# A change to a kernel

A Trainium2 kernel in Tile for eight cores. Each change is traced through the code before it is run; then its result is given, and at the end why.

## The inputs

From the reference program:

~~~python
D_MODEL = 1024
BATCH = 1
SEQ = 512
DEPTH = 1
FOX_HEADS = 8
FOX_HEAD_DIM = 64
FOX_WIDTH = FOX_HEADS * FOX_HEAD_DIM
Q_BLOCK = 128
SSD_HEADS = 8
SSD_HEAD_DIM = 64
SSD_WIDTH = SSD_HEADS * SSD_HEAD_DIM
SSD_GROUPS = 2
SSD_STATE = 64
SSD_CONV = 4
SSD_CHUNK = 128
SSD_CONV_DIM = SSD_WIDTH + 2 * SSD_GROUPS * SSD_STATE
S5_GROUP = 16
S5_WIDTH = 512
S5_GROUPS = S5_WIDTH // S5_GROUP
S5_STATE = 64
D_FF = 2816
FFN_CONV = 3
N_BRANCH = 3
BRANCH_WIDTH = 512
ALPHA = (2 * DEPTH) ** 0.25
BETA = (8 * DEPTH) ** -0.25
LN_EPS = 1e-5
RMS_EPS = 1e-5
D_IN_PROJ = 3 * FOX_WIDTH + FOX_HEADS + SSD_WIDTH + SSD_CONV_DIM + SSD_HEADS + S5_WIDTH + N_BRANCH * D_MODEL
kernel_name = "fox_ssd_s5_gated_hybrid_deepnorm"
_first_inputs = setup_float32
_narrow_inputs = setup_float32
~~~

The reference program's inputs, by name, type and shape, before any split over the cores:

~~~text
x: bfloat16 [1, 512, 1024]
w_in: bfloat16 [1, 1024, 6416]
fox_f_bias: bfloat16 [1, 8]
ssd_conv_w: bfloat16 [1, 4, 768]
ssd_conv_b: bfloat16 [1, 768]
ssd_dt_bias: bfloat16 [1, 8]
ssd_a_log: bfloat16 [1, 8]
ssd_d: bfloat16 [1, 8]
ssd_norm_w: bfloat16 [1, 512]
s5_a_re: bfloat16 [1, 32, 64]
s5_a_im: bfloat16 [1, 32, 64]
s5_b_re: bfloat16 [1, 32, 64, 16]
s5_b_im: bfloat16 [1, 32, 64, 16]
s5_c_re: bfloat16 [1, 32, 16, 64]
s5_c_im: bfloat16 [1, 32, 16, 64]
s5_log_step: bfloat16 [1, 32]
s5_d: bfloat16 [1, 512]
s5_w_glu: bfloat16 [1, 512, 512]
s5_b_glu: bfloat16 [1, 512]
w_branch: bfloat16 [1, 3, 512, 1024]
b_gate: bfloat16 [1, 3, 1024]
w_out: bfloat16 [1, 1024, 1024]
ln1_g: bfloat16 [1, 1024]
ln1_b: bfloat16 [1, 1024]
ffn_w_up: bfloat16 [1, 1024, 5632]
ffn_conv_w: bfloat16 [1, 3, 5632]
ffn_conv_b: bfloat16 [1, 5632]
ffn_w_down: bfloat16 [1, 2816, 1024]
ln2_g: bfloat16 [1, 1024]
ln2_b: bfloat16 [1, 1024]
~~~

## The kernel

This version passes the check below.

~~~python
import math
import ml_dtypes
import numpy as np
import concourse.bass as bass
from concourse import mybir
F32 = mybir.dt.float32
BF = mybir.dt.bfloat16
A = mybir.AluOpType
AF = mybir.ActivationFunctionType
AX = mybir.AxisListType
ALL8 = ("core_a", "core_b", "hbm")
GROUPS = [list(range(8))]
O_Q, O_K, O_V, O_F, O_Z, O_X, O_DT, O_U, O_G = 0, 512, 1024, 1536, 1544, 2056, 2824, 2832, 3344
DFF = 2816
ALPHA = 2.0 ** 0.25
MAGIC = 12582912.0
def input_shard_spec():
    return {
        "fox_f_bias": (None, ALL8),
        "ssd_dt_bias": (None, ALL8),
        "ssd_a_log": (None, ALL8),
        "ssd_d": (None, ALL8),
        "s5_a_re": (None, ALL8, None),
        "s5_a_im": (None, ALL8, None),
        "s5_b_re": (None, ALL8, None, None),
        "s5_b_im": (None, ALL8, None, None),
        "s5_c_re": (None, ALL8, None, None),
        "s5_c_im": (None, ALL8, None, None),
        "s5_log_step": (None, ALL8),
        "s5_d": (None, ALL8),
        "b_gate": (None, None, ALL8),
    }
def _const_table():
    p = np.arange(128)
    ident = np.eye(128, dtype=np.float32)
    mask_t = np.where(p[None, :] < p[:, None], -1e30, 0.0)
    mask_q = np.where(p[None, :] > p[:, None], 1e30, 0.0)
    half = np.where((p[:, None] // 64) == (p[None, :] // 64), 1.0, 0.0)[:, ::64]
    dvec = np.tile(np.arange(9), (128, 1))
    cvec = np.tile(np.arange(64), (128, 1))
    sgn = np.where(p < 64, 1.0, -1.0)[:, None]
    gmask = np.stack([(p // 16 == g) for g in range(4)], 1)
    cols = [ident, mask_t, mask_q, dvec, cvec, sgn, -sgn, gmask, half]
    offs, o = [], 0
    for c in cols:
        offs.append((o, o + c.shape[1]))
        o += c.shape[1]
    return np.concatenate(cols, 1).astype(ml_dtypes.bfloat16), offs
def kernel(tc, ins, outs):
    nc = tc.nc
    V, S, G, T, Y = nc.vector, nc.scalar, nc.gpsimd, nc.tensor, nc.sync
    out = outs[0][0]
    x, w_in = ins["x"][0], ins["w_in"][0]
    pid = nc.partition_id()
    table, offs = _const_table()
    ctab = nc.inline_tensor(table, name="ctab")
    import contextlib
    st = contextlib.ExitStack()
    ET = mybir.EngineType
    with st:
        st.enter_context(tc.manual_schedule(engines={ET.PE, ET.Activation, ET.DVE, ET.Pool}))
        sb = st.enter_context(tc.sbuf_pool(name="sb", bufs=1))
        pp = st.enter_context(tc.psum_pool(name="pp", bufs=8))
        W32 = {"cum", "cfb", "ab", "th", "th2", "zt", "sz", "yg", "yr", "ax", "ax1",
               "yr2", "angt", "ang", "bt1", "bt2", "ct1", "ct2", "r1", "r2", "gs", "g1", "h1", "h2", "sinc", "sp", "am",
               "y1", "y2", "e0", "e1", "e2", "e3", "tsb", "w_fdr", "lg0", "lg1", "lg2", "lg3", "sg0", "sg1", "sg2",
               "fs00", "fs01", "fs10", "fs11", "fs20", "fs21"}
        W16 = {"mt0", "mt1", "mt2", "mt3", "pb0", "pb1", "pb2", "pb3", "pts0", "pts1", "pts2", "pts3", "xh1", "xh2", "sq",
               "mg0", "mg1", "mg2", "x1t", "ob", "vT", "eya", "eyb", "xbb", "tgl", "eyc", "fv2", "fg2"}
        TAGS = {"xs": "big_a", "ro": "big_a", "ncm": "big_b", "rx": "big_b"}
        def tl(shape, dt, name):
            if name in W32:
                return sb.tile(shape, dt, name=name, tag="w32", bufs=14)
            if name in W16:
                return sb.tile(shape, dt, name=name, tag="w16", bufs=8)
            if name in TAGS:
                return sb.tile(shape, dt, name=name, tag=TAGS[name])
            return sb.tile(shape, dt, name=name)
        rot = [0]
        def bank(i, dt=F32, n=512):
            return pp.tile([128, n], dt, name="bk", tag=f"b{i}", bufs=1)
        def ps(dt=F32, n=512):
            rot[0] += 1
            return bank((rot[0] - 1) % 6, dt, n)
        xs = tl([128, 4, 1024], BF, "xs")
        xr = x.rearrange("(b p) d -> p b d", p=128)
        ct = tl([128, table.shape[1]], BF, "ct")
        ls = tl([128, 4], BF, "ls")
        sar = tl([4, 2, 2, 64], BF, "sar")
        b1 = tl([128, 4, 16], BF, "b1")
        cn1 = tl([64, 2, 64], BF, "cn1")
        w3 = w_in.rearrange("(k p) c -> p k c", p=128)
        w_fd = tl([128, 8, 2], BF, "w_fd")
        wall = sb.tile([128, 7, 8, 128], BF, name="wall", tag="big16a")
        w_uc, w_xb, w_qk, w_vz = [wall[:, i] for i in range(4)]
        w_g = [wall[:, 4 + r] for r in range(3)]
        grp = pid // 4
        colb = tl([128, 17], BF, "colb")
        cbb = tl([128, 2], BF, "cbb")
        nwq = tl([128, 4], BF, "nwq")
        bgl = tl([1, 512], BF, "bgl")
        cw = ins["ssd_conv_w"][0].rearrange("k c -> c k")
        one = lambda n: ins[n][0].rearrange("(c o) -> c o", o=1)
        def wcol(q, dst, off, n=64):
            q.dma_start(out=dst, in_=w3[:, :, bass.ds(off, n)])
        V.memset(colb[:], 0.0)
        V.memset(cbb[:], 0.0)
        with nc.allow_non_contiguous_dma(reason="small parameters"):
            S.dma_start(out=ct[:], in_=ctab[:, :])
            G.dma_start(out=ls[:], in_=ins["s5_log_step"][0].partition_broadcast(128))
            Y.dma_start(out=xs[:, 0, :], in_=xr[:, 0, :])
            Y.dma_start(out=xs[:, 1, :], in_=xr[:, 1, :])
            for i, nm in enumerate(("s5_a_re", "s5_a_im")):
                S.dma_start(out=sar[:, i], in_=ins[nm][0].unsqueeze(1).to_broadcast([4, 2, 64]))
            for i, off in enumerate((O_F, O_DT)):
                S.dma_start(out=w_fd[:, :, i:i + 1], in_=w3[:, :, bass.ds(off + pid, 1)])
            G.dma_start(out=colb[0:64, 0:1], in_=ins["fox_f_bias"][0].partition_broadcast(64))
            G.dma_start(out=colb[64:128, 0:1], in_=ins["ssd_dt_bias"][0].partition_broadcast(64))
            Y.dma_start(out=xs[:, 2, :], in_=xr[:, 2, :])
            Y.dma_start(out=xs[:, 3, :], in_=xr[:, 3, :])
            G.dma_start(out=colb[:, 1:2], in_=ins["ssd_a_log"][0].partition_broadcast(128))
            G.dma_start(out=colb[64:128, 13:17], in_=cw[bass.ds(640 + grp * 64, 64), :])
            G.dma_start(out=colb[0:64, 9:13], in_=cw[bass.ds(pid * 64, 64), :])
            G.dma_start(out=colb[64:128, 9:13], in_=cw[bass.ds(512 + grp * 64, 64), :])
            wcol(Y, w_uc[:, :, 0:64], O_U + pid * 64)
            wcol(Y, w_uc[:, :, 64:128], O_X + 640 + grp * 64)
            wcol(Y, w_xb[:, :, 0:64], O_X + pid * 64)
            wcol(Y, w_xb[:, :, 64:128], O_X + 512 + grp * 64)
            for i, nm in enumerate(("s5_b_re", "s5_b_im")):
                G.dma_start(out=b1[64 * i:64 * i + 64], in_=ins[nm][0].rearrange("g n h -> n g h"))
            cbc = ins["ssd_conv_b"][0].rearrange("(c o) -> c o", o=1)
            G.dma_start(out=cbb[0:64, 1:2], in_=cbc[bass.ds(640 + grp * 64, 64), :])
            G.dma_start(out=cbb[0:64, 0:1], in_=cbc[bass.ds(pid * 64, 64), :])
            G.dma_start(out=cbb[64:128, 0:1], in_=cbc[bass.ds(512 + grp * 64, 64), :])
            wcol(Y, w_vz[:, :, 0:64], O_V + pid * 64)
            wcol(Y, w_vz[:, :, 64:128], O_Z + pid * 64)
            wcol(Y, w_qk[:, :, 0:64], O_Q + pid * 64)
            wcol(Y, w_qk[:, :, 64:128], O_K + pid * 64)
            for i, nm in enumerate(("s5_c_re", "s5_c_im")):
                Y.dma_start(out=cn1[:, i, :], in_=ins[nm][0].rearrange("g h n -> (g h) n"))
            G.dma_start(out=colb[0:64, 5:6], in_=one("s5_d"))
            G.dma_start(out=colb[64:128, 2:3], in_=ins["ssd_d"][0].partition_broadcast(64))
            for r in range(3):
                wcol(Y, w_g[r], O_G + r * 1024 + pid * 128, 128)
            Y.dma_start(out=colb[:, 6:9], in_=ins["b_gate"][0].rearrange("r d -> d r"))
            Y.dma_start(out=nwq[:], in_=ins["ssd_norm_w"][0].rearrange("(q a) -> q a", a=4))
            Y.dma_start(out=bgl[:], in_=ins["s5_b_glu"][:, :])
        wge = tl([128, 4, 512], BF, "wge")
        Y.dma_start(out=wge[:], in_=ins["s5_w_glu"][0].rearrange("(q a) c -> q a c", a=4))
        wab = sb.tile([128, 3, 4, 1024], BF, name="wab", tag="big24")
        for r in (1, 0, 2):
            Y.dma_start(out=wab[:, r], in_=ins["w_branch"][0, r].rearrange("(q a) c -> q a c", a=4))
        wu = tl([128, 8, 704], BF, "wu")
        wu3 = ins["ffn_w_up"][0].rearrange("(k p) c -> p k c", p=128)
        wo = tl([128, 8, 1024], BF, "wo")
        Y.dma_start(out=wo[:], in_=ins["w_out"][0].rearrange("(k p) c -> p k c", p=128))
        xres = tl([64, 1024], BF, "xres")
        Y.dma_start(out=xres[:], in_=x[bass.ds(pid * 64, 64), :])
        lnr = tl([16, 128], BF, "lnr")
        for i, nm in enumerate(("ln1_g", "ln1_b")):
            Y.dma_start(out=lnr[8 * i:8 * i + 8], in_=ins[nm][0].rearrange("(t p) -> t p", p=128))
        MS = (128, 128, 96)
        fcr = tl([4, 2, 352], BF, "fcr")
        for h in range(2):
            Y.dma_start(out=fcr[0:3, h, :], in_=ins["ffn_conv_w"][0][:, bass.ds(DFF * h + pid * 352, 352)])
            Y.dma_start(out=fcr[3:4, h, :], in_=ins["ffn_conv_b"][:, bass.ds(DFF * h + pid * 352, 352)])
        lng = tl([128, 2, 512], BF, "lng")
        for i, nm in enumerate(("ln2_g", "ln2_b")):
            for h in range(2):
                Y.dma_start(out=lng[64 * h:64 * h + 64, i, :],
                            in_=ins[nm][0, 512 * h:512 * h + 512].partition_broadcast(64))
        wdv = ins["ffn_w_down"][0].rearrange("(r c) d -> r c d", r=8)
        wdt = [None] * 3
        def load_up(h):
            G.memset(wu[:, 0, 352 * h:352 * h + 1], 0.0)
            Y.dma_start(out=wu[:, :, 352 * h:352 * h + 352], in_=wu3[:, :, bass.ds(DFF * h + pid * 352, 352)])
        def load_down(m, lo=0, hi=None):
            nk = (8, 8, 6)[m]
            hi = nk if hi is None else hi
            if lo == 0:
                wdt[m] = sb.tile([128, nk, 1024], BF, name=f"wd{m}", tag=("big24", "big16a", "big16b")[m])
            G.memset(wdt[m][:, lo, 0:1], 0.0)
            if m < 2:
                Y.dma_start(out=wdt[m][:, lo:hi], in_=wdv[lo:hi, 128 * m:128 * m + 128].rearrange("r c d -> c r d"))
                return
            for r in range(8):
                Y.dma_start(out=wdt[m][16 * r:16 * r + 16, lo:hi],
                            in_=wdv[r, 256:352].rearrange("(p a) d -> p a d", a=6)[:, lo:hi])
        def cst(i):
            return ct[:, offs[i][0]:offs[i][1]]
        idb, mask_t, mask_q, dvec, cvec, sgnb, nsgnb, gmaskb, halfb = [cst(i) for i in range(9)]
        oneb = tl([128, 512], BF, "oneb")
        V.memset(oneb[:], 1.0)
        twos = tl([1, 64], BF, "twos")
        V.memset(twos[:], 2.0)
        def keep_warm(n):
            wps = ps()
            for _ in range(n):
                T.matmul(wps[:], lhsT=oneb[:, 0:128], rhs=oneb[:], start=True, stop=True)
        keep_warm(5)
        nhalf = tl([128, 4], F32, "nhalf")
        V.memset(nhalf[:], -0.5)
        avg = tl([128, 128], BF, "avg")
        V.memset(avg[:], 1.0 / 1024)
        eps = tl([128, 1], F32, "eps")
        V.memset(eps[:], 1e-5)
        eps4 = tl([128, 1], F32, "eps4")
        V.memset(eps4[:], 4e-5)
        onesr = tl([128, 512], F32, "onesr")
        V.memset(onesr[:], 1.0)
        ca = tl([128, 4 * 592], BF, "ca")
        V.memset(ca[:], 0.0)
        bbp = tl([128, 4 * 80], BF, "bbp")
        V.memset(bbp[:], 0.0)
        dec = tl([128, 4, 64], F32, "dec")
        hp = tl([128, 4, 64], BF, "hp")
        V.memset(hp[:, :, 0:1], 0.0)
        sg6 = tl([128, 6], F32, "sg6")
        V.tensor_copy(sg6[:], ct[:, offs[5][0]:offs[7][1]])
        sgn, nsgn, gmask = sg6[:, 0:1], sg6[:, 1:2], sg6[:, 2:6]
        xtg = sb.tile([128, 16, 512], BF, name="xtg", tag="big16b")
        xT = xtg[:, 0:8, :]
        tg = xtg[0:64, 8:16, :].rearrange("p (g y) l -> p g (y l)", g=4)
        def xt_pe(b):
            tp = ps(BF, 1024)
            for k in range(8):
                T.transpose(tp[:, k * 128:k * 128 + 128], xs[:, b, k * 128:k * 128 + 128], idb)
            return tp[:].rearrange("p (k r) -> p k r", k=8)
        def xt_copy(b, tv, whole=False):
            if whole:
                V.tensor_copy(xT[:, :, b * 128:b * 128 + 128], tv)
                return
            V.tensor_copy(xT[:, 0:4, b * 128:b * 128 + 128], tv[:, 0:4, :])
            S.copy(xT[:, 4:8, b * 128:b * 128 + 128], tv[:, 4:8, :])
        def frac(dst, src, tmp):
            V.tensor_scalar(tmp, src, MAGIC, MAGIC, op0=A.add, op1=A.subtract)
            V.tensor_tensor(dst, src, tmp, op=A.subtract)
        step = tl([128, 4], F32, "step")
        S.activation(step[:], ls[:], AF.Exp)
        tv0 = xt_pe(0)
        sps = ps(BF, 1024)
        for i in range(2):
            T.transpose(sps[:, 4 * i:4 * i + 4], sar[:, i].rearrange("g t n -> g (t n)"), idb[0:4, 0:4])
        keep_warm(1)
        tv1 = xt_pe(1)
        keep_warm(1)
        tv2 = xt_pe(2)
        keep_warm(1)
        tv3 = xt_pe(3)
        keep_warm(3)
        xt_copy(0, tv0)
        lam = tl([128, 4], F32, "lam")
        V.tensor_scalar(lam[:], sps[:, 0:4], -1e-4, None, op0=A.min)
        aim = tl([128, 4], F32, "aim")
        V.tensor_copy(aim[:], sps[:, 4:8])
        xt_copy(1, tv1)
        lr = tl([128, 4], F32, "lr")
        V.tensor_tensor(lr[:], lam[:], step[:], op=A.mult)
        turn = tl([128, 4], F32, "turn")
        tq = tl([128, 4], F32, "tq")
        V.scalar_tensor_tensor(turn[:], aim[:], 1.0 / (2 * math.pi), step[:], op0=A.mult, op1=A.mult)
        mag = tl([128, 4, 9], F32, "mag")
        tmp_m = tl([128, 4, 9], F32, "tmp_m")
        dv_b = dvec.unsqueeze(1).to_broadcast([128, 4, 9])
        V.tensor_tensor(tmp_m[:], lr[:].unsqueeze(2).to_broadcast([128, 4, 9]), dv_b, op=A.mult)
        frac(turn[:], turn[:], tq[:])
        t8 = tl([128, 4], F32, "t8")
        V.tensor_scalar(t8[:], turn[:], 8.0, None, op0=A.mult)
        xt_copy(2, tv2, True)
        S.activation(mag[:], tmp_m[:], AF.Exp)
        frac(t8[:], t8[:], tq[:])
        ang = tl([128, 2, 292], F32, "ang")
        angt = tl([128, 2, 292], F32, "angt")
        a_s = ang[:, 1, 0:36].rearrange("p (g d) -> p g d", g=4)
        a_c = ang[:, 1, 36:292].rearrange("p (g c) -> p g c", g=4)
        w_fdr = tl([128, 8, 128], BF, "w_fdr")
        def rep(i):
            S.copy(w_fdr[:, :, 64 * i:64 * i + 64], w_fd[:, :, i:i + 1].to_broadcast([128, 8, 64]))
        rep(0)
        rep(1)
        xt_copy(3, tv3, True)
        na = tl([128, 1], F32, "na")
        S.activation(na[:], colb[:, 1:2], AF.Exp)
        def proj(w):
            o = ps()
            for k in range(8):
                T.matmul(o[:], lhsT=w[:, k, :], rhs=xT[:, k, :], start=(k == 0), stop=(k == 7))
            return o
        fd = proj(w_fdr)
        V.tensor_tensor(a_s, turn[:].unsqueeze(2).to_broadcast([128, 4, 9]), dv_b, op=A.mult)
        V.tensor_tensor(a_c, t8[:].unsqueeze(2).to_broadcast([128, 4, 64]),
                        cvec.unsqueeze(1).to_broadcast([128, 4, 64]), op=A.mult)
        V.tensor_scalar(ang[:, 0, :], ang[:, 1, :], 0.25, None, op0=A.add)
        sb0 = tl([128, 1], F32, "sb0")
        V.tensor_scalar(sb0[:], colb[:, 0:1], nsgn, None, op0=A.mult)
        frac(ang[:], ang[:], angt[:])
        k4 = tl([128, 8, 4], F32, "k4")
        nre, t0, t1, den, kre, kim, t2, t3 = [k4[:, i, :] for i in range(8)]
        V.tensor_tensor(t0, lam[:], lam[:], op=A.mult)
        V.tensor_tensor(t1, aim[:], aim[:], op=A.mult)
        V.tensor_tensor(den, t0, t1, op=A.add)
        V.reciprocal(den, den)
        V.tensor_scalar(na[:], na[:], -1.0, None, op0=A.mult)
        G.tensor_copy(dec[:], mag[:, :, 8:9].to_broadcast([128, 4, 64]))
        G.memset(dec[:, :, 0:1], 0.0)
        sp = tl([128, 512], F32, "sp")
        S.activation(sp[:], fd[:], AF.Softplus, scale=nsgn, bias=sb0[:])
        uc = proj(w_uc)
        dgx = tl([128, 4, 128], BF, "dgx")
        dgc = tl([128, 4, 64], BF, "dgc")
        G.tensor_tensor(dgc[64:128], idb[64:128, 64:128].unsqueeze(1).to_broadcast([64, 4, 64]),
                        colb[64:128, 13:17].unsqueeze(2).to_broadcast([64, 4, 64]), op=A.mult)
        G.tensor_tensor(dgx[:], idb.unsqueeze(1).to_broadcast([128, 4, 128]),
                        colb[:, 9:13].unsqueeze(2).to_broadcast([128, 4, 128]), op=A.mult)
        junk = tl([1, 2], F32, "junk")
        S.activation(junk[:], nhalf[0:1, 0:2], AF.Silu)
        cs = tl([128, 2, 292], F32, "cs")
        S.activation(cs[:], ang[:], AF.Sin, scale=6.283185)
        COS, SIN = cs[:, 0, 36:292], cs[:, 1, 36:292]
        sinc = tl([128, 256], F32, "sinc")
        G.tensor_copy(sinc[0:64], SIN[64:128])
        G.tensor_copy(sinc[64:128], SIN[0:64])
        cbf = tl([128, 2], F32, "cbf")
        G.tensor_copy(cbf[:], cbb[:])
        cum = tl([128, 512], F32, "cum")
        V.tensor_tensor_scan(cum[:], onesr[:], sp[:], 0.0, op0=A.mult, op1=A.add)
        cfb = tl([128, 512], F32, "cfb")
        ab = tl([128, 512], F32, "ab")
        for h in range(2):
            sl = slice(64 * h, 64 * h + 64)
            V.tensor_scalar(cfb[sl], cum[0:64], -1.0, None, op0=A.mult)
        for h in (1, 0):
            sl = slice(64 * h, 64 * h + 64)
            V.tensor_scalar(ab[sl], cum[64:128], na[64:128], None, op0=A.mult)
        ncm = tl([128, 4, 512], F32, "ncm")
        for i in range(4):
            G.tensor_tensor(ncm[:, i, 128 * i:128 * i + 128], cfb[:, 128 * i:128 * i + 128], mask_q, op=A.add)
            if i > 0:
                G.tensor_copy(ncm[:, i, 0:128 * i], cfb[:, 0:128 * i])
        ucb = tl([128, 512], BF, "ucb")
        S.copy(ucb[:], uc[:])
        u = ucb[0:64]
        rot[0] = 0
        xb = proj(w_xb)
        xbb = tl([128, 512], BF, "xbb")
        S.copy(xbb[:], xb[:])
        def conv(lhs, src, m):
            o = ps()
            T.matmul(o[0:m, :], lhsT=lhs[:, 3, :], rhs=src, start=True, stop=False, skip_group_check=True)
            for k in (1, 2, 3):
                T.matmul(o[0:m, k:512], lhsT=lhs[:, 3 - k, :], rhs=src[:, 0:512 - k], start=False, stop=(k == 3),
                         skip_group_check=True)
            return o
        cps = ps(BF, 1024)
        T.transpose(cps[:, 0:64], cn1[:].rearrange("p t n -> p (t n)"), idb[0:64, 0:64])
        T.transpose(cps[0:64, 64:128], cn1[:, 1, :], idb[0:64, 0:64])
        T.transpose(cps[64:128, 64:128], cn1[:, 0, :], idb[0:64, 0:64])
        cc = conv(dgc[64:128], ucb[64:128], 64)
        vz = proj(w_vz)
        c2 = tl([64, 512], BF, "c2")
        bm2 = tl([64, 512], BF, "bm2")
        xs2 = tl([128, 512], BF, "xs2")
        S.activation(c2[:], cc[0:64, :], AF.Silu, bias=cbf[0:64, 1:2])
        cx = conv(dgx, xbb[:], 128)
        sz = tl([128, 512], F32, "sz")
        S.activation(sz[64:128], vz[64:128, :], AF.Silu)
        vT = tl([128, 512], BF, "vT")
        S.copy(vT[64:128], vz[0:64, :])
        b2s = tl([128, 4, 16], F32, "b2s")
        V.tensor_scalar(b2s[0:64], b1[64:128], -1.0, None, op0=A.mult)
        V.tensor_copy(b2s[64:128], b1[0:64])
        PQ = tl([128, 2, 4, 9], F32, "PQ")
        V.tensor_tensor(PQ[:], cs[:, :, 0:36].rearrange("p t (g d) -> p t g d", g=4),
                        mag[:].unsqueeze(1).to_broadcast([128, 2, 4, 9]), op=A.mult)
        p1, q1 = PQ[:, 0, :, 1], PQ[:, 1, :, 1]
        V.tensor_scalar(nre, p1, -1.0, None, op0=A.add)
        V.tensor_tensor(t1, q1, aim[:], op=A.mult)
        V.tensor_tensor(t2, q1, lam[:], op=A.mult)
        V.tensor_tensor(t0, nre, lam[:], op=A.mult)
        V.tensor_tensor(t3, nre, aim[:], op=A.mult)
        V.tensor_tensor(t0, t0, t1, op=A.add)
        V.tensor_tensor(t2, t2, t3, op=A.subtract)
        V.tensor_tensor(kre, t0, den, op=A.mult)
        V.tensor_tensor(kim, t2, den, op=A.mult)
        kre_b = kre.unsqueeze(2).to_broadcast([128, 4, 16])
        kim_b = kim.unsqueeze(2).to_broadcast([128, 4, 16])
        bb = tl([128, 2, 4, 16], F32, "bb")
        tb = tl([128, 2, 4, 16], F32, "tb")
        V.tensor_tensor(bb[:, 0], b1[:], kre_b, op=A.mult)
        V.tensor_tensor(tb[:, 0], b2s[:], kim_b, op=A.mult)
        V.tensor_tensor(bb[:, 1], b2s[:], kre_b, op=A.mult)
        V.tensor_tensor(tb[:, 1], b1[:], kim_b, op=A.mult)
        V.tensor_tensor(bb[:, 0], bb[:, 0], tb[:, 0], op=A.add)
        V.tensor_tensor(bb[:, 1], bb[:, 1], tb[:, 1], op=A.subtract)
        bad = tl([128, 8, 4, 16], BF, "bad")
        bt1 = tl([128, 8, 4, 16], F32, "bt1")
        bt2 = tl([128, 8, 4, 16], F32, "bt2")
        def dgh(ap):
            return ap.rearrange("p g d -> p d g")[:, 0:8, :].unsqueeze(3).to_broadcast([128, 8, 4, 16])
        def bgh(ap):
            return ap.unsqueeze(1).to_broadcast([128, 8, 4, 16])
        V.tensor_tensor(bt1[:], dgh(PQ[:, 0]), bgh(bb[:, 0]), op=A.mult)
        V.tensor_tensor(bt2[:], dgh(PQ[:, 1]), bgh(bb[:, 1]), op=A.mult)
        V.tensor_copy(bbp[:].rearrange("p (g x) -> p g x", x=80)[:, :, 0:16], bb[:, 0])
        V.tensor_tensor(bad[:], bt1[:], bt2[:], op=A.add)
        c12 = tl([128, 2, 64], F32, "c12")
        V.tensor_scalar(c12[:, 0], cps[:, 0:64], sgn, None, op0=A.mult)
        V.tensor_scalar(c12[:, 1], cps[:, 64:128], -1.0, None, op0=A.mult)
        ct1 = tl([128, 4, 9, 16], F32, "ct1")
        ct2 = tl([128, 4, 9, 16], F32, "ct2")
        for (dst, i) in ((ct1, 0), (ct2, 1)):
            G.tensor_tensor(dst[:], PQ[:, i].unsqueeze(3).to_broadcast([128, 4, 9, 16]),
                            c12[:, i].rearrange("p (g h) -> p g h", g=4).unsqueeze(2).to_broadcast([128, 4, 9, 16]),
                            op=A.mult)
        am = tl([128, 4, 128], F32, "am")
        G.tensor_tensor(am[:], ab[:].rearrange("p (b l) -> p b l", b=4),
                        mask_t.unsqueeze(1).to_broadcast([128, 4, 128]), op=A.add)
        tps = ps(BF, 1024)
        for d in range(8):
            T.transpose(tps[0:64, d * 128:d * 128 + 128], bad[:, d].rearrange("p g h -> p (g h)"), idb)
        qk = proj(w_qk)
        tsb = tl([64, 1024], BF, "tsb")
        S.copy(tsb[:], tps[0:64, :])
        S.activation(xs2[64:128], cx[0:64, :], AF.Silu, bias=cbf[0:64, 0:1])
        S.activation(bm2[:], cx[64:128, :], AF.Silu, bias=cbf[64:128, 0:1])
        xsd = tl([128, 512], BF, "xsd")
        G.tensor_tensor(xsd[64:128], xs2[64:128], sp[64:128], op=A.mult)
        qT = tl([64, 512], BF, "qT")
        kT = tl([64, 512], BF, "kT")
        S.activation(qT[:], qk[0:64, :], AF.Copy, scale=-0.125)
        S.copy(kT[:], qk[64:128, :])
        hb = tl([128, 4], F32, "hb")
        tgt = [tl([128, 8, 64], BF, f"tgate{r}") for r in range(3)]
        gps_ = [None] * 3
        def gate(r, lo=0, hi=8):
            if lo == 0:
                gps_[r] = bank((6, 5, 6)[r])
            for k in range(lo, hi):
                T.matmul(gps_[r][:], lhsT=w_g[r][:, k, :], rhs=xT[:, k, :], start=(k == 0), stop=(k == 7))
        def gate_t(r):
            S.activation(tgt[r][:].rearrange("p s f -> p (s f)"), gps_[r][:], AF.Tanh, scale=0.5, bias=hb[:, r:r + 1])
        rgt = [tl([128, 8, 64], BF, f"rgt{r}") for r in range(3)]
        rb = [tl([128, 4, 64], BF, f"rb{r}") for r in range(3)]
        PAT = dict(rearrange="R (p a) S f -> S (R p) a f", sizes={"a": 4})
        GPAT = dict(rearrange="R p S f -> S p R f")
        s64 = lambda ap: ap.rearrange("p (s f) -> p s f", s=8)
        cx1 = tc.collective(replica_groups=GROUPS, shared_outs=[t[:] for t in rgt + rb], sems=6)
        c = cx1.__enter__()
        gate(0, 0, 4)
        for g in range(4):
            V.tensor_scalar(tg[:, g, :], tsb[:], gmask[0:64, g:g + 1], None, op0=A.mult)
        cav = ca[:].rearrange("p (g x) -> p g x", x=592)[:, :, 0:576].rearrange("p g (d k) -> p g d k", k=64)
        V.tensor_tensor(cav[:, :, :, 0:16], ct1[:], ct2[:], op=A.add)
        ident2 = tl([64, 2, 64], BF, "ident2")
        a_hi = float(ml_dtypes.bfloat16(2 * ALPHA))
        for k, v in enumerate((a_hi, 2 * ALPHA - a_hi)):
            V.tensor_scalar(ident2[:, k, :], idb[0:64, 0:64], v, None, op0=A.mult)
        scj = tl([128, 128], F32, "scj")
        sc = tl([128, 4], F32, "sc")
        for b in range(4):
            V.tensor_tensor_reduce(scj[:], ab[:, b * 128:b * 128 + 128], idb, -1.0, 0.0, op0=A.mult, op1=A.add,
                                   accum_out=sc[:, b:b + 1])
        V.tensor_scalar(hb[:, 0:3], colb[:, 6:9], 0.5, None, op0=A.mult)
        dd = tl([64, 1], F32, "dd")
        V.tensor_copy(dd[:], colb[0:64, 5:6])
        u3 = u.rearrange("p (c j) -> p c j", j=8)
        xps = bank(2)
        for g in range(4):
            for j in range(8):
                d = 7 - j
                T.matmul(xps[:, g * 64:g * 64 + 64], lhsT=tg[:, g, d * 128:d * 128 + 128], rhs=u3[:, :, j],
                         start=(j == 0), stop=(j == 7))
        def CA(g, d0, d1=None):
            d1 = d0 + 1 if d1 is None else d1
            return ca[:, g * 576 + d0 * 64:g * 576 + d1 * 64]
        kps = bank(3)
        for g in range(4):
            T.matmul(kps[0:64, :], lhsT=bbp[:, g * 64:g * 64 + 64], rhs=CA(g, 0, 8), start=(g == 0), stop=(g == 3))
        es = [tl([128, 512], F32, f"e{j}") for j in range(4)]
        S.activation(junk[:], nhalf[0:1, 0:2], AF.Exp)
        def decay(j):
            n = 512 - 128 * j
            S.activation(es[j][:, 0:128], am[:, j, :], AF.Exp, bias=sc[:, j:j + 1])
            if j < 3:
                S.activation(es[j][:, 128:n], ab[:, j * 128 + 128:512], AF.Exp, bias=sc[:, j:j + 1])
        decay(0)
        kt = tl([64, 8, 64], BF, "kt")
        S.copy(kt[:, 1:8, :], kps[0:64, 64:512].rearrange("p (d k) -> p d k", k=64))
        for j in range(1, 4):
            decay(j)
        vps = bank(4, BF, 1024)
        for b in range(4):
            T.transpose(vps[:, b * 64:b * 64 + 64], vT[64:128, b * 128:b * 128 + 128], idb[64:128, 64:128])
        for b in range(4):
            T.transpose(vps[:, 256 + b * 64:320 + b * 64], xsd[64:128, b * 128:b * 128 + 128], idb[64:128, 64:128])
        vx = tl([128, 8, 64], BF, "vx")
        S.copy(vx[:], vps[:, 0:512].rearrange("p (b c) -> p b c", b=8))
        vn, xdt = vx[:, 0:4], vx[:, 4:8]
        dsk = tl([128, 64], BF, "dsk")
        G.tensor_tensor(dsk[64:128], idb[64:128, 64:128], colb[64:128, 2:3].to_broadcast([64, 64]), op=A.mult)
        r1 = tl([128, 256], F32, "r1")
        r2 = tl([128, 256], F32, "r2")
        gs = tl([128, 256], F32, "gs")
        V.tensor_tensor(r1[:], xps[:, 0:256], COS, op=A.mult)
        V.tensor_tensor(r2[0:64], xps[64:128, 0:256], SIN[0:64], op=A.mult)
        V.scalar_tensor_tensor(r2[64:128], xps[0:64, 0:256], -1.0, SIN[64:128], op0=A.mult, op1=A.mult)
        V.tensor_tensor(r1[:], r1[:], r2[:], op=A.add)
        V.scalar_tensor_tensor(kt[:, 0, :], idb[0:64, 0:64], dd[:], kps[0:64, 0:64], op0=A.mult, op1=A.add)
        V.tensor_tensor_scan(gs[:], dec[:].rearrange("p g c -> p (g c)"), r1[:], 0.0, op0=A.mult, op1=A.add)
        mns = [tl([128, 1], F32, f"mn{i}") for i in range(4)]
        lgs = [tl([128, 512], F32, f"lg{i}") for i in range(4)]
        l02, l3 = bank(5), bank(0)
        lps = [l02[:, 0:128], None, l02[:, 128:512], l3[:]]
        def score(i):
            n = 128 * (i + 1)
            T.matmul(lps[i], lhsT=qT[:, i * 128:i * 128 + 128], rhs=kT[:, 0:n], start=True, stop=True)
        for i in (0, 2, 3):
            score(i)
        g0, g13, g2 = bank(2), bank(3), bank(1)
        gps = [g0[:], g13[:, 0:384], g2[:, 0:256], g13[:, 384:512]]
        for j in range(4):
            T.matmul(gps[j], lhsT=bm2[:, j * 128:j * 128 + 128], rhs=c2[:, j * 128:512], start=True, stop=True)
        yps = bank(7)
        y3 = yps[0:64, :].rearrange("p (c j) -> p c j", j=8)
        for d in range(8):
            T.matmul(y3[:, :, d:8], lhsT=kt[:, d, :], rhs=u3[:, :, 0:8 - d], start=(d == 0), stop=False, skip_group_check=True)
        l1 = bank(4)
        lps[1] = l1[:, 0:256]
        score(1)
        h1 = tl([128, 256], F32, "h1")
        h2 = tl([128, 256], F32, "h2")
        G.tensor_tensor(h1[:], gs[:], COS, op=A.mult)
        V.scalar_tensor_tensor(h2[0:64], gs[64:128], -1.0, sinc[64:128], op0=A.mult, op1=A.mult)
        V.tensor_tensor(h2[64:128], gs[0:64], sinc[0:64], op=A.mult)
        V.tensor_tensor(hp[:, :, 1:64], h1[:].rearrange("p (g c) -> p g c", g=4)[:, :, 0:63],
                        h2[:].rearrange("p (g c) -> p g c", g=4)[:, :, 0:63], op=A.add)
        for i in (0, 2, 3, 1):
            n = 128 * (i + 1)
            V.tensor_tensor_reduce(lgs[i][:, 0:n], lps[i], ncm[:, i, 0:n], 1.0, 3.0e38, op0=A.add, op1=A.min,
                                   accum_out=mns[i][:])
        gate(0, 4, 8)
        for g in range(4):
            for j in range(8):
                T.matmul(y3[:, :, j], lhsT=CA(g, j + 1), rhs=hp[:, g, :], start=False, stop=(g == 3 and j == 7),
                         skip_group_check=True)
        gy = tl([64, 512], BF, "gy")
        g1 = tl([64, 512], F32, "g1")
        pbs = [tl([128, 512], BF, f"pb{i}") for i in range(4)]
        rs4 = tl([128, 4], F32, "rs4")
        def num(i):
            n = 128 * (i + 1)
            S.activation(pbs[i][:, 0:n], lgs[i][:, 0:n], AF.Exp, scale=-1.0, bias=mns[i][:], accum_out=rs4[:, i:i + 1])
        num(0)
        num(2)
        gate_t(0)
        S.activation(g1[:], yps[0:64, :], AF.Square, scale=0.044715 ** 0.5)
        num(3)
        num(1)
        mts = [tl([128, 512], BF, f"mt{j}") for j in range(4)]
        def mul(e, j):
            n = 512 - 128 * j
            e.tensor_tensor(mts[j][:, 0:n], gps[j], es[j][:, 0:n], op=A.mult)
        mul(V, 0)
        V.scalar_tensor_tensor(g1[:], g1[:], 1.0, yps[0:64, :], op0=A.add, op1=A.mult)
        S.activation(g1[:], g1[:], AF.Tanh, scale=(2 / math.pi) ** 0.5)
        mul(V, 1)
        mul(V, 2)
        mul(V, 3)
        incs = {}
        def send(dst, src, i, pat):
            incs[i] = (c.remote_dma_broadcast_einops(dst[:], src, remote_sem=c.sems[i], **pat), dst)
        def arrive(i):
            return c.wait_inc(c.sems[i], incs[i][0], acquire=[incs[i][1][:]])
        V.scalar_tensor_tensor(gy[:], g1[:], 1.0, yps[0:64, :], op0=A.add, op1=A.mult)
        send(rgt[0], tgt[0][:], 3, GPAT)
        send(rb[2], s64(gy[:]), 2, PAT)
        V.reciprocal(rs4[:], rs4[:])
        dgs = []
        for i in range(4):
            dgs.append(tl([128, 128], BF, f"dg{i}"))
            V.tensor_scalar(dgs[i][:], idb, rs4[:, i:i + 1], None, op0=A.mult)
        pts_ = []
        def fox_t(i):
            n = 128 * (i + 1)
            pt = (p02, p1, p02, p3)[i][:, (0, 0, 128, 0)[i]:]
            for j in range(i + 1):
                T.matmul(pt[:, j * 128:j * 128 + 128], lhsT=pbs[i][:, j * 128:j * 128 + 128], rhs=dgs[i][:], start=True, stop=True)
            pts = tl([128, 512], BF, f"pts{i}")
            S.copy(pts[:, 0:n], pt[:, 0:n])
            pts_.append(pts)
        def pv(i):
            for j in range(i + 1):
                T.matmul(ya[0:64, i * 128:i * 128 + 128], lhsT=vn[:, j, :], rhs=pts_[i][:, j * 128:j * 128 + 128],
                         start=(j == 0), stop=(j == i))
        gate(1)
        ys = bank(0)
        T.matmul(ys[64:128, :], lhsT=dsk[64:128], rhs=xs2[64:128], start=True, stop=False, skip_group_check=True)
        for j in range(4):
            n = 512 - 128 * j
            T.matmul(ys[64:128, j * 128:512], lhsT=xdt[:, j, :], rhs=mts[j][:, 0:n], start=False, stop=(j == 3),
                     skip_group_check=True)
        p02, p1, p3 = bank(4), bank(2), bank(3)
        for i in range(4):
            fox_t(i)
        gate(2, 0, 4)
        yg = tl([128, 512], BF, "ygb")
        V.tensor_tensor(yg[64:128], ys[64:128, :], sz[64:128], op=A.mult)
        send(rb[1], s64(yg[64:128]), 1, PAT)
        load_up(0)
        arrive(2)
        arrive(1)
        sq = tl([128, 4, 64], BF, "sqr")
        V.tensor_tensor(sq[:], rb[1][:], rb[1][:], op=A.mult)
        rqg = tl([128, 256], BF, "rqg")
        V.tensor_scalar(rqg[:], rb[2][:].rearrange("p a f -> p (a f)"), 0.25, None, op0=A.mult)
        gate_t(1)
        ya = bank(1)
        for i in range(4):
            pv(i)
        eya = tl([64, 512], BF, "eya")
        S.copy(eya[:], ya[0:64, :])
        send(rb[0], s64(eya[:]), 0, PAT)
        mq = bank(4)
        for a in range(4):
            T.matmul(mq[0:64, 0:2], lhsT=sq[:, a, :], rhs=halfb, start=(a == 0), stop=(a == 3))
        rq = tl([64, 2], F32, "rq")
        V.tensor_scalar(rq[:], mq[0:64, 0:2], 1.0 / 256, 1e-5, op0=A.mult, op1=A.add)
        G.tensor_tensor(rq[:], rq[:], nhalf[0:64, 0:2], op=A.pow)
        send(rgt[1], tgt[1][:], 4, GPAT)
        rbn = tl([128, 4, 64], BF, "rbn")
        V.tensor_tensor(rbn[:], rb[1][:], nwq[:].unsqueeze(2).to_broadcast([128, 4, 64]), op=A.mult)
        rqx = tl([64, 2, 64], BF, "rqx")
        V.tensor_copy(rqx[:], rq[:].unsqueeze(2).to_broadcast([64, 2, 64]))
        gl = bank(2)
        for a2 in range(4):
            for a in range(4):
                T.matmul(gl[:, a2 * 64:a2 * 64 + 64], lhsT=wge[:, a, :].rearrange("p (q a) -> p a q", a=4)[:, a2, :],
                         rhs=rb[2][:, a, :], start=(a == 0), stop=False)
            T.matmul(gl[:, a2 * 64:a2 * 64 + 64], lhsT=bgl[:, :].rearrange("p (q a) -> p a q", a=4)[:, a2, :],
                     rhs=twos[:], start=False, stop=True)
        tgl = tl([128, 256], BF, "tgl")
        S.activation(tgl[:], gl[:, 0:256], AF.Tanh, scale=0.25)
        rbp = bank(4)
        T.matmul(rbp[:, 0:64], lhsT=rqx[:].rearrange("p g q -> p (g q)"), rhs=idb[0:64, 0:64], start=True, stop=True)
        gate(2, 4, 8)
        gate_t(2)
        eyb = tl([128, 4, 64], BF, "eyb")
        V.tensor_tensor(eyb[:], rbn[:], rbp[:, 0:64].unsqueeze(1).to_broadcast([128, 4, 64]), op=A.mult)
        eyc = tl([128, 4, 64], BF, "eyc")
        V.scalar_tensor_tensor(eyc[:].rearrange("p a f -> p (a f)"), tgl[:], 1.0, rqg[:], op0=A.add, op1=A.mult)
        arrive(0)
        send(rgt[2], tgt[2][:], 5, GPAT)
        load_up(1)
        arrive(3)
        arrive(4)
        arrive(5)
        cx1.__exit__(None, None, None)
        load_down(1, 0, 4)
        def branch(r, y):
            m = tl([128, 512], BF, f"mg{r}")
            for c_ in range(2):
                pr = ps()
                for t in range(4 * c_, 4 * c_ + 4):
                    for a in range(4):
                        T.matmul(pr[:, t % 4 * 64:t % 4 * 64 + 64], lhsT=wab[:, r, a, t * 128:t * 128 + 128], rhs=y[:, a, :],
                                 start=(a == 0), stop=(a == 3))
                sl = slice(256 * c_, 256 * c_ + 256)
                V.scalar_tensor_tensor(m[:, sl], rgt[r][:].rearrange("p s f -> p (s f)")[:, sl], 1.0, pr[:, 0:256],
                                       op0=A.add, op1=A.mult)
                if r == 1:
                    G.tensor_tensor(m0[:, sl], m0[:, sl], m[:, sl], op=A.add)
                if r == 2:
                    V.tensor_tensor(mg[:].rearrange("p s f -> p (s f)")[:, sl], m0[:, sl], m[:, sl], op=A.add)
            return m
        mg = tl([128, 8, 64], BF, "mg")
        m0 = branch(0, rb[0])
        branch(1, eyb)
        branch(2, eyc)
        load_down(0, 0, 3)
        fct = ps(BF, 1024)
        for m in range(3):
            for h in range(2):
                T.transpose(fct[0:MS[m], 4 * (2 * m + h):4 * (2 * m + h) + 4], fcr[:, h, 128 * m:128 * m + MS[m]], idb[0:4, 0:4])
        T.transpose(fct[:, 32:48], lnr[:], idb[0:16, 0:16])
        fcol = tl([128, 6, 4], F32, "fcol")
        V.tensor_copy(fcol[:, 0:4].rearrange("p a b -> p (a b)"), fct[:, 0:16])
        V.tensor_copy(fcol[0:96, 4:6].rearrange("p a b -> p (a b)"), fct[0:96, 16:24])
        lnp = tl([128, 2, 8], F32, "lnp")
        V.tensor_copy(lnp[:].rearrange("p a b -> p (a b)"), fct[:, 32:48])
        S.activation(junk[:], eps[0:1, 0:1].to_broadcast([1, 2]), AF.Abs_reciprocal_sqrt)
        v8 = lambda ap: ap.rearrange("p (t f) -> p t f", f=64)
        mo = [bank(6), bank(7)]
        for t in range(8):
            for k in range(2):
                T.matmul(mo[t // 4][:, t % 4 * 64:t % 4 * 64 + 64], lhsT=xres[:, t * 128:t * 128 + 128], rhs=ident2[:, k, :],
                         start=(k == 0 and t % 4 == 0), stop=False, skip_group_check=True)
        for c_ in range(2):
            for t in range(8):
                for r in range(4 * c_, 4 * c_ + 4):
                    T.matmul(mo[t // 4][:, t % 4 * 64:t % 4 * 64 + 64], lhsT=wo[:, r, t * 128:t * 128 + 128], rhs=mg[:, r, :],
                             start=False, stop=(r == 7), skip_group_check=True)
        def layernorm(src, gi, outs_, tag, done):
            y = tl([128, 512], F32, f"y{tag}")
            yq = sb.tile([128, 8, 2, 64], BF, name=f"yq{tag}", tag="yq")
            st_ = ps()
            for c in range(2):
                S.activation(yq[:, 4 * c:4 * c + 4, 1, :], v8(src[c][:, 0:256]), AF.Square)
                V.tensor_copy(yq[:, 4 * c:4 * c + 4, 0, :], v8(src[c][:, 0:256]))
                for t in range(4 * c, 4 * c + 4):
                    T.matmul(st_[:, 0:128], lhsT=avg[:], rhs=yq[:, t].rearrange("p a f -> p (a f)"),
                             start=(t == 0), stop=(t == 7), skip_group_check=True)
            mu = st_[:, 0:64]
            mus = tl([128, 64], F32, f"mus{tag}")
            mub = mus[:].unsqueeze(1).to_broadcast([128, 4, 64])
            m2 = tl([128, 64], F32, f"m2{tag}")
            vr = tl([128, 64], F32, f"vr{tag}")
            S.activation(m2[:], mu, AF.Square)
            V.tensor_copy(mus[:], mu)
            V.tensor_tensor(vr[:], st_[:, 64:128], m2[:], op=A.subtract)
            S.activation(vr[:], vr[:], AF.Abs_reciprocal_sqrt, bias=eps4[:])
            xh = [tl([128, 4, 64], BF, f"xh{tag}{c}") for c in range(2)]
            for c in range(2):
                yc = v8(y[:, 256 * c:256 * c + 256])
                V.tensor_tensor(yc, v8(src[c][:, 0:256]), mub, op=A.subtract)
                V.tensor_tensor(xh[c][:], yc, vr[:].unsqueeze(1).to_broadcast([128, 4, 64]), op=A.mult)
                for i in range(4):
                    t = 4 * c + i
                    g_, b_ = lnp[:, gi, t:t + 1], lnp[:, gi + 1, t:t + 1]
                    if i % 2 == 1:
                        V.tensor_scalar(outs_[c][:, i, :], xh[c][:, i, :], g_, b_, op0=A.mult, op1=A.add)
                    elif i == 2:
                        G.tensor_scalar(outs_[c][:, i, :], xh[c][:, i, :], g_, b_, op0=A.mult, op1=A.add)
                    else:
                        S.activation(outs_[c][:, i, :], xh[c][:, i, :], AF.Identity, bias=b_, scale=g_)
                done(c)
        x1t = [tl([128, 4, 64], BF, f"x1t{i}") for i in range(2)]
        rxt = tl([128, 2, 8, 4, 64], BF, "rx")
        rx = [rxt[:, i] for i in range(2)]
        ax1 = tl([128, 512], F32, "ax1")
        with tc.collective(replica_groups=GROUPS, shared_outs=[rxt[:]], sems=2) as c3:
            inc3 = []
            def done1(i):
                inc3.append(c3.remote_dma_broadcast_einops(rx[i].rearrange("p r t f -> p r (t f)"),
                                                           x1t[i][:].rearrange("p t f -> p (t f)"),
                                                           remote_sem=c3.sems[i], repeat="R p f -> S p R f"))
            layernorm(mo, 0, x1t, "1", done1)
            load_down(0, 3, 8)
            load_down(1, 4, 8)
            for i in range(2):
                G.tensor_scalar(v8(ax1[:, 256 * i:256 * i + 256]), x1t[i][:], ALPHA, None, op0=A.mult)
            for i in range(2):
                wt = c3.wait_inc(c3.sems[i], inc3[i], acquire=[rx[i]])
        S.activation(junk[:], nhalf[0:1, 0:2], AF.Silu)
        keep_warm(14)
        rh = [tl([128, (8, 8, 6)[m], 64], BF, f"rh{m}") for m in range(3)]
        hms = [tl([128, 8, 64], BF, f"hm{m}") for m in range(3)]
        dn = [bank(6), bank(7)]
        ups = {}
        ub_ = iter((0, 1, 2, 5, 0))
        def up(m, h, lo=0, hi=8):
            n, o = MS[m], 352 * h + 128 * m
            if lo == 0:
                ups[m, h] = bank(next(ub_))
            for k in range(lo, hi):
                T.matmul(ups[m, h][0:n, :], lhsT=wu[:, k, o:o + n], rhs=rx[k // 4][:, :, k % 4, :],
                         start=(k == 0), stop=(k == 7))
        up(0, 1, 0, 4)
        up(0, 0, 0, 4)
        up(0, 1, 4, 8)
        up(0, 0, 4, 8)
        with tc.collective(replica_groups=GROUPS, shared_outs=[t[:] for t in rh], sems=3) as c:
            def tap0(s, m, h, u_):
                n, fc = MS[m], fcol[:, 2 * m + h, :]
                S.activation(s[0:n], u_[0:n], AF.Identity, bias=fc[0:n, 3:4], scale=fc[0:n, 2:3])
            def taps(s, m, h, u_):
                n, fc = MS[m], fcol[:, 2 * m + h, :]
                for k in (1, 2):
                    V.scalar_tensor_tensor(s[0:n, k:512], u_[0:n, 0:512 - k], fc[0:n, 2 - k:3 - k], s[0:n, k:512],
                                           op0=A.mult, op1=A.add)
            inc = []
            hb = [bank(3), bank(4)]
            V.memset(hb[0][0:96, 0:2], 0.0)
            for m in range(2):
                n = MS[m]
                s1 = tl([128, 512], F32, f"fs{m}1")
                s0 = tl([128, 512], F32, f"fs{m}0")
                sg = tl([128, 512], F32, f"sg{m}")
                hf = hms[m][:].rearrange("p s f -> p (s f)")
                if m > 0:
                    up(m, 1)
                tap0(s1, m, 1, ups[m, 1])
                taps(s1, m, 1, ups[m, 1])
                if m > 0:
                    up(m, 0)
                tap0(s0, m, 0, ups[m, 0])
                S.activation(sg[0:n], s1[0:n], AF.Silu)
                taps(s0, m, 0, ups[m, 0])
                if m == 0:
                    load_down(2)
                G.tensor_tensor(hf[0:n], sg[0:n], s0[0:n], op=A.mult)
                if m == 1:
                    c.wait_inc(c.sems[0], inc[0], acquire=[rh[0][:]])
                inc.append(c.remote_dma_broadcast_einops(rh[m][:], hms[m][:], remote_sem=c.sems[m], **GPAT))
            hf = hms[2][0:96].rearrange("p s f -> p (s f)")
            s1 = tl([128, 512], F32, "fs21")
            s0 = tl([128, 2, 256], F32, "fs20")[0:96]
            v2 = tl([128, 2, 256], BF, "fv2")[0:96]
            sg = tl([128, 2, 256], BF, "fg2")[0:96]
            fc = fcol[0:96, 4, :]
            up(2, 1)
            for c2_ in range(2):
                b = hb[c2_]
                for k in range(8):
                    if c2_ == 1:
                        T.matmul(b[0:96, 0:2], lhsT=wu[:, k, 256:352], rhs=rx[k // 4][:, 3, k % 4, 62:64],
                                 start=(k == 0), stop=(k == 7), skip_group_check=True)
                    T.matmul(b[0:96, 2:258], lhsT=wu[:, k, 256:352], rhs=rx[k // 4][:, 4 * c2_:4 * c2_ + 4, k % 4, :],
                             start=(k == 0 and c2_ == 0), stop=(k == 7), skip_group_check=True)
            tap0(s1, 2, 1, ups[2, 1])
            taps(s1, 2, 1, ups[2, 1])
            for c2_ in range(2):
                b, sc = hb[c2_], s0[:, c2_]
                S.activation(sc, b[0:96, 2:258], AF.Identity, bias=fc[:, 3:4], scale=fc[:, 2:3])
                if c2_ == 0:
                    S.activation(sg.rearrange("p a f -> p (a f)"), s1[0:96], AF.Silu)
                V.scalar_tensor_tensor(sc, b[0:96, 1:257], fc[:, 1:2], sc, op0=A.mult, op1=A.add)
                V.scalar_tensor_tensor(v2[:, c2_], b[0:96, 0:256], fc[:, 0:1], sc, op0=A.mult, op1=A.add)
                V.tensor_tensor(hf[:, 256 * c2_:256 * c2_ + 256], sg[:, c2_], v2[:, c2_], op=A.mult)
            c.wait_inc(c.sems[1], inc[1], acquire=[rh[1][:]])
            i0 = c.remote_dma_broadcast_einops(rh[2][:], hms[2][0:96], remote_sem=c.sems[2],
                                               rearrange="R (p a) S f -> S (R p) a f", sizes={"a": 6})
            c.wait_inc(c.sems[2], i0, acquire=[rh[2][:]])
        S.activation(junk[:], eps[0:1, 0:1].to_broadcast([1, 2]), AF.Abs_reciprocal_sqrt)
        for m in range(2):
            for r in range(8):
                for t in range(8):
                    T.matmul(dn[t // 6][:, t % 6 * 64:t % 6 * 64 + 64], lhsT=wdt[m][:, r, t * 128:t * 128 + 128], rhs=rh[m][:, r, :],
                             start=(m == 0 and r == 0 and t % 6 == 0), stop=False, skip_group_check=True)
        for t in range(8):
            for a in range(6):
                T.matmul(dn[t // 6][:, t % 6 * 64:t % 6 * 64 + 64], lhsT=wdt[2][:, a, t * 128:t * 128 + 128], rhs=rh[2][:, a, :],
                         start=False, stop=(a == 5), skip_group_check=True)
        ob = tl([128, 512], BF, "ob")
        ro = tl([128, 8, 512], BF, "ro")
        y2 = tl([128, 8, 64], BF, "y2")
        q2 = tl([128, 8, 64], BF, "q2")
        rot[0] = 0
        yr = [ps(BF, 1024), ps(BF, 1024)]
        st2 = ps()
        for c in range(2):
            lo, hi = (0, 6, 8)[c:c + 2]
            V.tensor_tensor(y2[:, lo:hi], v8(dn[c][:, 0:64 * (hi - lo)]), v8(ax1[:, 64 * lo:64 * hi]), op=A.add)
            S.activation(q2[:, lo:hi], y2[:, lo:hi], AF.Square)
            for t in range(lo, hi):
                h = t // 4
                T.transpose(yr[t % 4 // 2][64 * h:64 * h + 64, t % 2 * 128:t % 2 * 128 + 128], y2[:, t, :], idb)
            for k, src in enumerate((y2, q2)):
                for t in range(lo, hi):
                    for h in range(2):
                        T.matmul(st2[64 * h:64 * h + 64, k:k + 1], lhsT=src[:, t, :], rhs=avg[:, 0:1],
                                 start=(t == 0 and k == 0), stop=(t == 7), skip_group_check=True)
        sv = tl([128, 5], F32, "sv")
        V.tensor_copy(sv[:, 0:2], st2[:, 0:2])
        V.scalar_tensor_tensor(sv[:, 2:3], sv[:, 0:1], sv[:, 0:1], sv[:, 1:2], op0=A.mult, op1=A.subtract)
        S.activation(sv[:, 3:4], sv[:, 2:3], AF.Abs_reciprocal_sqrt, scale=-1.0, bias=eps[:])
        V.scalar_tensor_tensor(sv[:, 4:5], sv[:, 0:1], -1.0, sv[:, 3:4], op0=A.mult, op1=A.mult)
        S.activation(ob[:, 256:512], yr[1][:, 0:256], AF.Identity, bias=sv[:, 4:5], scale=sv[:, 3:4])
        V.tensor_scalar(ob[:, 0:256], yr[0][:, 0:256], sv[:, 0:1], sv[:, 3:4], op0=A.subtract, op1=A.mult)
        with tc.collective(replica_groups=GROUPS, shared_outs=[ro[:]], sems=2) as c4:
            inc4 = []
            for c in range(2):
                sl = slice(256 * c, 256 * c + 256)
                V.tensor_tensor(ob[:, sl], ob[:, sl], lng[:, 0, sl], op=A.mult)
                V.tensor_tensor(ob[:, sl], ob[:, sl], lng[:, 1, sl], op=A.add)
                inc4.append(c4.remote_dma_broadcast_einops(ro[:, :, sl], ob[:, sl], remote_sem=c4.sems[c], repeat="R p f -> S p R f"))
            for c in range(2):
                c4.wait_inc(c4.sems[c], inc4[c], acquire=[ro[:, :, 256 * c:256 * c + 256]])
        ov = out.rearrange("(r t) d -> t r d", r=8)
        for c in range(2):
            for h in range(2):
                o = 512 * h + 256 * c
                (Y, S)[h].dma_start(out=ov[:, :, o:o + 256], in_=ro[64 * h:64 * h + 64, :, 256 * c:256 * c + 256])
~~~

## The check

Each version is built for the chip and then run in the instruction-level simulator with its race detector on. The run must end, and the outputs must be finite and agree with the reference within bounds. A version can fail by a data race, a semaphore race, a deadlock, NaN or inf, wrong values, a read of memory that it has not written, or a refusal by the build. The simulator fills memory that was never written with NaN and refuses most reads of bytes that still belong to an earlier tile. Tile gives a tile its slot at its first write; tiles of one tag take their slots in the order in which the code first writes them, while other ready work may be reordered; a deadlock over slots is found when the kernel is built. The race detector takes semaphore waits and drains, with what follows from them, as order. Queue order serves between TensorE's matmuls and transposes, except in the row-tile case below; on another engine it does not order a compute instruction's write after an earlier compute instruction's read, whatever the distance. It also counts as data races, when nothing orders them, two engines on one PSUM bank and 32-partition quadrant, reads included; two matmuls from different row tiles of one tiling mode into one bank and quadrant; and two Pool instructions in which different Q7 cores both read or both write the same 16 partitions, the cores being counted from each operand's start partition. A wait on an engine's compute instruction covers its earlier compute instructions. Most reads of SBUF or PSUM bytes last written under another tensor's name are refused, padding included.

## Change 1, to the kernel above

~~~diff
--- before.py
+++ after.py
@@ -3,6 +3,8 @@
 import numpy as np
 import concourse.bass as bass
 from concourse import mybir
+from concourse.kernels.custom_comms.operand import get_peer_info
+from concourse.libnrt import PhysicalAddress, logical_to_physical_core_id
 F32 = mybir.dt.float32
 BF = mybir.dt.bfloat16
 A = mybir.AluOpType
@@ -30,6 +32,9 @@
         "s5_d": (None, ALL8),
         "b_gate": (None, None, ALL8),
     }
+def _to_first(pa, first):
+    at = [PhysicalAddress.from_phys(logical_to_physical_core_id(first + r, pa.node_id), node_id=pa.node_id) for r in range(8)]
+    return [get_peer_info(a, at[0]) for a in at]
 def _const_table():
     p = np.arange(128)
     ident = np.eye(128, dtype=np.float32)
@@ -867,14 +872,21 @@
         S.activation(ob[:, 256:512], yr[1][:, 0:256], AF.Identity, bias=sv[:, 4:5], scale=sv[:, 3:4])
         V.tensor_scalar(ob[:, 0:256], yr[0][:, 0:256], sv[:, 0:1], sv[:, 3:4], op0=A.subtract, op1=A.mult)
         with tc.collective(replica_groups=GROUPS, shared_outs=[ro[:]], sems=2) as c4:
-            inc4 = []
             for c in range(2):
                 sl = slice(256 * c, 256 * c + 256)
                 V.tensor_tensor(ob[:, sl], ob[:, sl], lng[:, 0, sl], op=A.mult)
                 V.tensor_tensor(ob[:, sl], ob[:, sl], lng[:, 1, sl], op=A.add)
-                inc4.append(c4.remote_dma_broadcast_einops(ro[:, :, sl], ob[:, sl], remote_sem=c4.sems[c], repeat="R p f -> S p R f"))
-            for c in range(2):
-                c4.wait_inc(c4.sems[c], inc4[c], acquire=[ro[:, :, 256 * c:256 * c + 256]])
+            for arm in tc.SwitchCoreId([ET.Pool], n=256):
+                rank = arm.logical % 8
+                ways = _to_first(arm.pa, arm.logical % 128 - rank)
+                for c in range(2):
+                    sl = slice(256 * c, 256 * c + 256)
+                    c4.remote_dma(ro[:, rank, sl], ob[:, sl], remote_sem=c4.sems[c], pid=ways[rank].peer_pid,
+                                  routing_id=ways[rank].peer_routing_id, dma_engine_mask=ways[rank].peer_dma_mask)
+                if rank == 0:
+                    for c in range(2):
+                        c4.wait_inc(c4.sems[c], sum(w.peer_dma_mask.bit_count() for w in ways),
+                                    acquire=[ro[:, :, 256 * c:256 * c + 256]])
         ov = out.rearrange("(r t) d -> t r d", r=8)
         for c in range(2):
             for h in range(2):
~~~

### Trace

1. The hunks, in order.
 - Imports: `get_peer_info`, `PhysicalAddress`, `logical_to_physical_core_id`. No buffer is touched.
 - `_to_first(pa, first)`: builds eight physical addresses and, for each, the peer information toward `at[0]`. Python only.
 - `inc4` and the broadcast `remote_dma_broadcast_einops(ro[:, :, sl], ob[:, sl], ...)` go, and so does the unconditional loop of two `wait_inc`.
 - A `tc.SwitchCoreId([ET.Pool], n=256)` comes in. Each arm issues two `remote_dma` calls, from `ob[:, sl]` to `ro[:, rank, sl]`, on `c4.sems[0]` and `c4.sems[1]`.
 - Only the arms with `rank == 0` keep two `wait_inc`, with a summed count and `acquire` on `ro`.
 - The output loop after the collective is unchanged. Tags touched: `big_b` (`ro`) and `w16` (`ob`).

2. Arm arithmetic. `rank = arm.logical % 8` and `first = arm.logical % 128 - rank`. For logical 0: rank 0, first 0. For logical 5: rank 5, first 0. For logical 77: rank 5, 77 - 5 = 72. For logical 127: rank 7, first 120. For logical 130: rank 2, 130 % 128 = 2, first 0, with `pa.node_id` supplying the node. In each case the address list runs over the eight cores of the group, and `at[rank]` is the arm's own core. How the library numbers nodes past 128 is not printed; the arms that an eight-core run takes are plain.

3. Direction of the sends. `get_peer_info(a, at[0]) for a in at` gives, at index `rank`, the pair of own core and core 0 of the group. The send uses `ways[rank].peer_pid`, `peer_routing_id` and `peer_dma_mask`. Could this reach every core, as the old broadcast did? The second member of every pair is `at[0]`, and each arm makes one call per half, using one pid. The function is named `_to_first`, and only rank 0 waits. The destination is therefore the SBUF of rank 0 alone. Ranks 1 to 7 send two pieces each and receive none.

4. Shapes and coverage on rank 0. `ro` is [128, 8, 512] BF. Source `ob[:, sl]` is [128, 256], and `ro[:, rank, sl]` is [128, 256]. For c = 0 and ranks 0, 1, ..., 7 the slices `ro[:, 0..7, 0:256]` fill the first half; c = 1 fills 256:512. The eight sends per half are disjoint and cover all 2 × 8 × 256 elements per partition, so rank 0 has a complete `ro`, its own piece included through the self pair.

5. Semaphore counts on rank 0. `c4.sems[0]` receives one send from each of eight ranks; the wait is for `sum(w.peer_dma_mask.bit_count() for w in ways)`, which charges one increment for each engine in each sender's mask. The Trainium skill says that each participating DMA engine posts a strongly ordered increment after its own data, and that only the full count means that everything landed. The two halves use two semaphores, so neither wait can be filled by the other half. Whether `remote_dma` increments exactly once per masked engine is not printed; the expression is consistent with that. Nothing visible makes this wait overrun.

6. Source side. `ob` is finished by two VectorE `tensor_tensor` operations per half, now all traced before the switch rather than interleaved with the sends. The sends read `ob[:, sl]` after those writes in trace order, so Tile has the dependency. No later instruction writes `ob`, and it is the last user of its `w16` slot. Dropping the wait on ranks 1 to 7 exposes no source reuse. `lng` is unaffected.

7. The removed block's waits. In the old code each core waited on both semaphores with `acquire=[ro[:, :, 256 * c:256 * c + 256]]`, which stood behind `in_=ro[64 * h:64 * h + 64, :, 256 * c:256 * c + 256]` on every core. Now only `if rank == 0:` has them. Are the output reads also confined to rank 0? The lines are
 `for c in range(2):`
 `    for h in range(2):`
 `        (Y, S)[h].dma_start(out=ov[:, :, o:o + 256], in_=ro[...])`
 at the level of `ov = ...`, outside the switch and outside the `with`. The switch names only `ET.Pool`, whereas these DMAs are on Y and S. They run on all eight cores.

8. What those reads meet on rank 3. First trip, c = 0, h = 0: o = 0, reading partitions 0..63, `ro[0:64, :, 0:256]`. A middle trip, c = 0, h = 1: o = 512, partitions 64..127. Last trip, c = 1, h = 1: o = 768, `ro[64:128, :, 256:512]`. Who wrote those bytes on rank 3 under the name `ro`? A search of the kernel finds `ro` as destination only in the `remote_dma` lines, and step 3 shows that these land in rank 0. Rank 3's own `ro[:, 3, sl]` is not written locally either.

9. What lies there instead. `TAGS` puts `ncm`, `rx` and `ro` under tag `big_b` in the pool with `bufs=1`. Sizes: `ncm` 4 × 512 × 4 = 8192 bytes per partition, `rx` 2 × 8 × 4 × 64 × 2 = 8192, `ro` 8 × 512 × 2 = 8192. The one slot is fully filled by `rx`, received through the broadcast in `c3` on every core. On ranks 1 to 7 the output DMAs thus read bytes last written as `rx`, which the check refuses. Could `shared_outs=[ro[:]]` count as a local write? It declares a destination for peers; it supplies no data. If the new tile were instead treated as blank, the bytes would be unwritten and the read would fall in the same class.

10. Remaining places. On rank 0 the output DMAs follow the Pool's waits through `acquire`, so their order is kept. Rank 0's `rx` was last read by the up matmuls before `ro` takes the slot; the readiness handling of a collective in which peers write only one core is not printed. The exit of `c4` without a wait on seven ranks is also unprinted library behaviour, so a semaphore complaint there is possible but not shown.

11. Weighing. The gather itself is coherent for rank 0: coverage, direction and counts agree. The fault is the output copy of ranks 1 to 7, which still reads the whole of `ro` though nothing writes it there; this holds on every schedule. Wrong or NaN output would be a later consequence of the same read, and a collective bookkeeping failure ranks below it as unseen. The forecast is a refused read of another tile's data on a core other than rank 0; the remaining chance of a pass rests on the simulator counting the declared shared output as written.

Verdict before the run: it reads memory that it has not written, or goes out of bounds (chance of passing: 12 in 100).

### Result

The version read memory that it had not written, or went out of bounds.

~~~text
concourse.bass_interp.WorkerFailure: Worker process crashed during simulation: 2 (exit code 1), 3 (exit code 1), 4 (exit code 1), 7 (exit code 1), 8 (exit code 1)
Worker 2 raised RuntimeError: Attempt to read data for sbuf tensor ro_1415 (id: 187) accessed memory that's potentially conflicting with
- xs_109 (line 82, id: 6)
(The other workers' errors are in this exception's `raised`, and on stderr.)
~~~

## Trying a fix

Steps 7 to 9 found it: worker 2 refuses a read of `ro_1415` (id 187). `TAGS` puts `ro` in `big_a`, so the old bytes are `xs_109` (id 6), not step 9's `rx`. The four output DMAs belong in the `rank == 0` arm, on its engine, Pool.

~~~diff
--- before.py
+++ after.py
@@ -888,7 +888,6 @@
                         c4.wait_inc(c4.sems[c], sum(w.peer_dma_mask.bit_count() for w in ways),
                                     acquire=[ro[:, :, 256 * c:256 * c + 256]])
-        ov = out.rearrange("(r t) d -> t r d", r=8)
-        for c in range(2):
-            for h in range(2):
-                o = 512 * h + 256 * c
-                (Y, S)[h].dma_start(out=ov[:, :, o:o + 256], in_=ro[64 * h:64 * h + 64, :, 256 * c:256 * c + 256])
+                        ov = out.rearrange("(r t) d -> t r d", r=8)
+                        for h in range(2):
+                            o = 512 * h + 256 * c
+                            G.dma_start(out=ov[:, :, o:o + 256], in_=ro[64 * h:64 * h + 64, :, 256 * c:256 * c + 256])
~~~

Only rank 0, whose `ro` is filled by all eight senders, now reads it, and each read waits for its own half's count inside the arm. The new risk is larger than the old one: ranks 1 to 7 write no output, so the check must take the result from the first core alone. A Pool DMA inside a switch arm is a smaller risk, since the sends are already issued there. Chance of passing: 60 in 100.

The patched version passed the check.

The run confirms that with the output DMAs in the `rank == 0` arm no refused read is left, and that the check does not need output stores by ranks 1 to 7. It does not show what those cores' `out` then holds; the patched version was not run on a chip. The patch cures the fault, and gives up those stores and the split of the four DMAs over queues Y and S. The code shows no other place to mend.

## Why change 1 failed

The rule is the check's: most reads of SBUF or PSUM bytes last written under another tensor's name are refused, as the output DMAs' read of `ro` was here. Before the change each core's broadcast wrote `ro` on all eight cores, and the waits with `acquire` put the output DMAs behind those writes. On ranks 1 to 7 a chip would copy stale `xs` bytes without stopping, while rank 0's rows are complete (not run).

The trace in hindsight. Steps 7 and 8 decided it. Step 1, "Tags touched: `big_b` (`ro`)", and step 9, "puts `ncm`, `rx` and `ro` under tag `big_b`", are false: `ro` is in `big_a` with `xs`. Step 10's "before `ro` takes the slot" repeats this for `rx`. Its "Pool's waits" is also false: by default `wait_inc` executes nothing and holds no engine; later accesses of the `acquire` buffers wait. Its doubt about seven ranks leaving `c4` without a wait is settled: the join pads the other arms to the largest count, and the patched version keeps that switch and passes.

To carry over. When a broadcast to all cores becomes a gather to one, check every later read of the destination on the other cores, and read the tag table to learn whose bytes it would meet there.
